# A change to a kernel

A Trainium2 kernel in raw Bass. Each change is traced through the code before it is run; then its result is given, and at the end why.

## The inputs

From the reference program:

~~~python
D_MODEL = 1024
BATCH = 1
SEQ = 512
DEPTH = 1
N_META = 16
BLOCK = 128
MLA_HEADS = 8
QK_NOPE = 64
QK_ROPE = 32
V_HEAD = 64
Q_LORA = 256
KV_LORA = 128
ROPE_THETA = 10000.0
MLA_WIDTH = MLA_HEADS * V_HEAD
CONV_CH = 512
CONV_K = 31
CONV_WIDTH = CONV_CH
MIX_WIDTH = MLA_WIDTH + CONV_WIDTH
IN_COLS = 2 * CONV_CH + Q_LORA + KV_LORA + QK_ROPE
N_KEYS = 128
N_EXPERTS = N_KEYS * N_KEYS
PEER_HEADS = 8
PEER_DK = 128
PEER_DK_HALF = PEER_DK // 2
PEER_TOPK = 16
PEER_CHUNK = 128
NORM_EPS = 1e-6
N_HEADS = 16
HEAD_DIM = 64
ATTN_WIDTH = N_HEADS * HEAD_DIM
KV_LATENT = 128
IDX_HEADS = 8
IDX_DIM = 64
TOPK_MAX = 256
Q_BLOCK = 128
RNN_WIDTH = 1024
RNN_BLOCKS = 16
RNN_BLOCK_DIM = RNN_WIDTH // RNN_BLOCKS
CONV_WIDTH_2 = 4
LRU_C = 8.0
SPLITS = (ATTN_WIDTH, KV_LATENT, IDX_HEADS * IDX_DIM, IDX_DIM, IDX_HEADS, ATTN_WIDTH, RNN_WIDTH, RNN_WIDTH, 2 * D_MODEL)
IN_WIDTH = sum(SPLITS)
_drawn_inputs = setup_inputs
def setup_inputs(seed=0):
    out = dict(first_inputs(seed))
    for name, value in second_inputs(seed + 1).items():
        if name != "x":
            out[name + "_2"] = value
    return out
def setup_inputs(seed=0):
    import zlib
    import numpy as np
    out = dict(_drawn_inputs(seed))
    spreads = {}
    factors = {'g_q': 3.404,
     'g_conv_ln': 2.803,
     'b_conv_ln': 3.157,
     'g_out_attn': 3.22,
     'g_out_conv': 3.092,
     'g_ffn_norm': 5.393,
     'norm_gain_2': 3.874,
     'b_merge_2': 28.15,
     'kv_norm_gain_2': 8.0,
     'idx_ln_gain_2': 5.772,
     'idx_ln_bias_2': 6.702,
     'conv_b_2': 7.345,
     'b_rg_a_2': 64.0,
     'b_rg_x_2': 64.0,
     'final_norm_gain_2': 31.141}
    for name, (base, spread) in spreads.items():
        noise = np.random.default_rng([zlib.crc32(name.encode()), seed]).standard_normal(out[name].shape)
        drawn = base * np.exp(spread * noise) if base else spread * noise
        out[name] = __import__('jax').numpy.asarray(drawn.astype(out[name].dtype))
    for name, factor in factors.items():
        out[name] = (out[name] * factor).astype(out[name].dtype)
    return out
~~~

## The kernel

This version passes the check below. Parts that the changes do not touch are left out, as marked.

~~~python
from contextlib import ExitStack
import numpy as np
import concourse.bass as bass
from concourse import mybir
F32 = mybir.dt.float32
F32R = mybir.dt.float32r
BF16 = mybir.dt.bfloat16
U32 = mybir.dt.uint32
ALU = mybir.AluOpType
ACT = mybir.ActivationFunctionType
AX = mybir.AxisListType
D = 1024
META = 16
S = 512
T = META + S
KT = D // 128
# ... lines 17 to 31 left out
SPILLED = 9
DENSE_AT = (0, 2, 4, 7, 9, 11, 14)
ORDER = []
for _n in range(N_GROUPS):
    _dense = sum(_n > _d for _d in DENSE_AT)
    ORDER.append(SPILLED + _dense if _n in DENSE_AT else _n - _dense)
# ... lines 38 to 43 stand in the diff
PADC = 14
QUADS = 8
HCOLS = 544
# ... lines 47 to 54 left out
def expert_steps():
    for i in range(8):
        yield "U", 0, i
    for n in range(N_GROUPS):
        for m in range(8):
            if n + 1 < N_GROUPS:
                if m == 0:
                    yield "U", n + 1, 0
                if m < 7:
# ... lines 64 to 71 stand in the diff
        if what == "V" or ORDER[n] >= SPILLED:
            crowded = what == "V" and n + 1 < N_GROUPS and ORDER[n + 1] < SPILLED
            cost.append(0 if (what, n) == ("U", 0) else 7 if crowded else 10)
            if (what, n, i) == ("V", N_GROUPS - 2, 3):
# ... lines 76 to 88 left out
        self.count, self.counts, self.planned = 0, {}, False
    def tell(self, *events):
        self.count += self.step
        for event in events:
            self.counts[event] = self.count
        return self.sem, self.step
    def at(self, *event):
        event = event[0] if len(event) == 1 else event
        return self.sem, self.counts[event] if self.planned else 1
class Plan:
    def step(self, *args, **kwargs):
        return self
    wait_ge = then_inc = dma_start = matmul = transpose = activation = copy = mul = sqrt = memset = step
    tensor_tensor = tensor_scalar = scalar_tensor_tensor = tensor_tensor_scan = tensor_reduce = step
    tensor_copy = reciprocal = max = max_index = match_replace = indirect_dma_start = step
# ... lines 104 to 110 stand in the diff
        s = Signal(ctx.enter_context(nc.semaphore(name)), step)
        signals.append(s)
        return s
    def sb(stack, name, shape, dt=F32):
        return stack.enter_context(nc.sbuf_tensor(name, shape, dt))
    banks = [ctx.enter_context(nc.psum_tensor(f"bank{i}", [128, 512], F32)) for i in range(4)]
    wide = [ctx.enter_context(nc.psum_tensor(f"wide{i}", [128, 1024], F32)) for i in range(2)]
    h = sb(ctx, "h", [128, KT, T])
    X = ExitStack()
    XH = sb(X, "XH", [128, KT, T], F32R)
    XL = sb(X, "XL", [128, KT, T], F32R)
    X.close()
    below_XH = sb(ctx, "below_XH", [128, KT, T])
    xtok = below_XH[:, :, 0:FETCH]
    below_XL = sb(ctx, "below_XL", [128, KT, T])
# ... lines 126 to 130 left out
    ident = cst[:, 0:128]
# ... lines 132 to 141 left out
    tmp = [sb(ctx, f"tmp{i}", [128, T]) for i in range(3)]
    sq = [sb(ctx, f"sq{i}", [128, T]) for i in range(2)]
    tmps = tmp + sq
    diag = sb(ctx, "diag", [128, 5, 128])
# ... lines 146 to 148 left out
    hx = [h[:, k, META:T] for k in range(KT)]
# ... lines 150 to 183 left out
    tapw = [PTall[:, 0:1024], Pall[:, 2 * T:2 * T + 1024],
            below_XH[:, :, :].rearrange("p k t -> p (k t)")[:, 2 * T:2 * T + 1024], flat_XL[:, T:T + 1024]]
    A.close()
    P = ExitStack()
    fetched = [sb(P, f"fetched{i}", [128, D]) for i in range(NEARLY)]
# ... lines 189 to 194 stand in the diff
    sv = sb(B, "sv", [128, 16, 16])
    siu = sb(B, "siu", [128, 16, 16], U32)
    sie = sb(B, "sie", [128, 16, 16], U32)
    code = sb(B, "code", [128, 2, 16], U32)
# ... lines 199 to 207 left out
    ijg = sb(B, "ijg", [128, 3, 128])
# ... lines 209 to 213 left out
    gs = [sb(B, f"gs{i}", [128, 128, 32]) for i in range(2)]
# ... lines 215 to 219 left out
    gates = ijg[:, 2, :].rearrange("p (h k) -> p h k", h=8)
    B.close()
    C = ExitStack()
    WTH = [sb(C, f"WTH{i}", [128, 8, REST], F32R) for i in range(2)]
    WTL = [sb(C, f"WTL{i}", [128, 8, REST], F32R) for i in range(2)]
# ... lines 225 to 284 left out
    def sum_of(bank, j, rows=128):
        return bank[0:rows, SUM_COLS * j:SUM_COLS * (j + 1)]
    def sums_of(bank, a, b, rows=128):
# ... lines 288 to 304 left out
    st_a = [signal(f"st_a{i}", 16) for i in range(3)]
    ld_g = [signal(f"ld_g{i}", 16) for i in range(3)]
    ld_a = [signal(f"ld_a{i}", 16) for i in range(5)]
    st_out = signal("st_out", 16)
    w_hi, w_lo, w_lo_dve = signal("w_hi"), signal("w_lo"), signal("w_lo_dve")
    gemm = signal("gemm")
# ... lines 311 to 328 left out
    qp_made, key_mm, routed, gate_exp = signal("qp_made"), signal("key_mm"), signal("routed"), signal("gate_exp")
    ijg_mm, ijg_made = signal("ijg_mm"), signal("ijg_made")
    hot, hot_gate, iota_out = signal("hot"), signal("hot_gate"), signal("iota_out")
    scat_mm, scat_out = signal("scat_mm"), signal("scat_out")
# ... lines 333 to 338 stand in the diff
    idx_out, idx_step, idx_mm = signal("idx_out"), signal("idx_step"), signal("idx_mm")
    relued, summed, topped = signal("relued"), signal("summed"), signal("topped")
# ... lines 341 to 347 left out
        signal(x) for x in ("lat_recip", "lat_norm", "lat_turned", "lat_o", "lat_gated"))
# ... lines 349 to 358 left out
    U_STEPS = [(n, i) for what, n, i in EXPERTS if what == "U"]
    U_AT = {ni: j for j, ni in enumerate(U_STEPS)}
    ROUTE_STEPS = 26
    bank_of = {}
# ... lines 363 to 369 stand in the diff
    def q_of(m):
# ... lines 371 to 377 stand in the diff
        return (w_lo_dve if on_vector(n) else w_lo).at(n)
    def buffer_of(row):
        if row < EARLY_PICKS:
            return row % NEARLY, row - NEARLY if row >= NEARLY else None
        x = row - EARLY_PICKS
        return x % NFETCH, row - NEARLY if x < NEARLY else row - NFETCH if x >= NFETCH else None
    def active(n, i):
        return (bank_of["U", 0, i] if n == 0 else tmps[U_AT[n, i] % 5])[:, 0:REST]
# ... lines 386 to 388 left out
    def tensor(pe):
# ... lines 390 to 402 left out
        def passes(o, s, xh, xl, a, b, x_ready, ks, shift, *told):
            for n, k in enumerate(ks):
                for sig, event in (x_ready(k) if x_ready else ()):
                    pe.wait_ge(*sig.at(event))
                c = (k + shift) * 128
                w1, w2 = wh[s][:, c:c + 128], wl[s][:, c:c + 128]
                x1, x2 = xh[:, k, a:b], xl[:, k, a:b]
                pe.matmul(o, w1, x1, start=n == 0, stop=False)
# ... lines 411 to 417 stand in the diff
            pe.wait_ge(*low_of(n))
# ... lines 419 to 425 stand in the diff
            for j, (a, m) in enumerate(tts):
                mm = pe.matmul(sum_of(bank, col + j, m), src[0:rows, a:a + m], ones[0:rows, 0:SUM_COLS],
                               start=first and j == 0, stop=last, skip_group_check=True)
            mm.then_inc(*sums.tell(name))
        def broadcast(name, n, bank):
            for j, (a, m) in enumerate(token_tiles(n)):
                pe.wait_ge(*spread.at(name, j))
                mm = pe.matmul(bank[:, a:a + m], ones[0:m, :], diag[0:m, j, 0:m], start=True, stop=True)
# ... lines 434 to 441 stand in the diff
        def first_products():
            bs = [[next_bank(("in", i, j), (z_out, ("in", i, j))) for j in range(2)] for i in range(2)]
            for i, k in [(0, 0)] + [(i, k + 1 - i) for k in range(KT - 1) for i in range(2)] + [(1, KT - 1)]:
# ... lines 445 to 504 left out
        def project_q(hd, bank=banks[2], key=2):
# ... lines 506 to 510 left out
        def project_k(pair, half, bank=banks[2], key=2):
# ... lines 512 to 515 left out
        def scores(n):
# ... lines 517 to 525 left out
            for a, b in [(0, min(cols, 512))] + ([(512, cols)] if cols > 512 else []):
                pe.matmul(wb[:, a:b], qb[:, qt * 128:qt * 128 + 128], kb[:, a:b], start=True, stop=False,
                          skip_group_check=True)
                da, db = max(a, d0), min(b, cols)
                mm = pe.matmul(wb[:, da:db], identb[:, :], cmaskb[:, da - d0:db - d0], start=False, stop=True,
                               skip_group_check=True)
            mm.then_inc(*scored.tell(n))
        def turn(n):
            qt = UNITS[n][1]
            P = Pb[n % 4]
# ... lines 536 to 541 left out
        def values(*units):
# ... lines 543 to 550 left out
            for i in range(qt):
                for v, pt, o in two:
                    pe.matmul(o, v[:, 1 + i, :], pt[:, i * 128:i * 128 + 128], start=False, stop=False,
                              skip_group_check=True)
            for n, (v, pt, o) in zip(units, two):
                pe.matmul(o, v[:, 1 + qt, :], pt[:, qt * 128:qt * 128 + 128], start=False, stop=True,
                          skip_group_check=True).then_inc(*valued.tell(n))
# ... lines 558 to 758 left out
        spilled = [0]
        def spill_steps():
            for n in range(SPILLED * 8):
# ... lines 762 to 765 left out
                bank_of["spill", n] = banks[b]
                w1s, w2s = wh[tile[0] % NSPLIT], wl[tile[0] % NSPLIT]
                for k in range(KT):
# ... lines 769 to 778 stand in the diff
                        spilled[0] += 1
                    stepped[0] += 1
                    yield
        stepped, steps_of_spills = [0], spill_steps()
        def spill():
            for _ in range(KT - stepped[0] % KT):
                next(steps_of_spills)
        def ahead(steps):
            while stepped[0] < min(steps, SPILLED * 8 * KT):
                next(steps_of_spills)
        def pick():
            pass
        drive_routing(route, spill, spilled, scatter, pick, ahead)
# ... lines 792 to 809 stand in the diff
        product(FH, FL, *full(("kx",), (idx_step, ("kx",))), x_ready=fresh_ready)
        pe.wait_ge(*h_added.at("rows"))
# ... lines 812 to 822 left out
        bank = next_bank("wx", (idx_out, ("wx",)))
# ... lines 824 to 828 left out
        bank = next_bank("mean", (idx_step, "centred"))
# ... lines 830 to 910 left out
        for what in ("q", "ga"):
# ... lines 912 to 966 left out
        def values2(n):
# ... lines 968 to 974 left out
            for i in range(qt + 1):
                mm = pe.matmul(o, ckv[:, i, :], ePT[n % 3][:, i * 128:i * 128 + 128], start=i == 0, stop=i == qt,
                               skip_group_check=True)
            mm.then_inc(*lat_mm.tell(("v", n)))
        def out_head(hd):
# ... lines 980 to 983 left out
            pe.matmul(PAIR[b0:b0 + 64, :], uv[:, hd, :], tmp[hd % 2][:, 0:512], start=True, stop=True,
                      skip_group_check=True).then_inc(*lat_mm.tell(("o", hd)))
# ... lines 986 to 1055 left out
        for m in range(5):
            product(mixed_high, mixed_low, *full(("out2", m), (h_added, ("out2", m))),
                    x_ready=mix2_ready if m == 0 else None)
# ... lines 1059 to 1076 left out
    def drive_routing(route, spill, spilled, scatter, pick, ahead=None):
        for tt in range(2):
# ... lines 1079 to 1088 left out
                pass
        picks = 10
# ... lines 1091 to 1112 stand in the diff
        tile = [0]
        def split_hi(n):
# ... lines 1115 to 1117 left out
            if n >= NSPLIT:
                act.wait_ge(*gemm.at("tile", n - NSPLIT))
            act.copy(wh[n % NSPLIT][:, :], wraw[n % NRAW][:, :]).then_inc(*w_hi.tell(n))
# ... lines 1121 to 1210 left out
        def soften(n):
# ... lines 1212 to 1215 left out
            act.activation(Pb[n % 4][:, 0:cols], wide[n % 2][:, 0:cols], ACT.Exp, bias=mx[n % 6][:, 0:1],
                           accum_out=mx[n % 6][:, 1:2]).then_inc(*softened.tell(n))
# ... lines 1218 to 1337 left out
        def scatter(t0):
            blk = t0 // 32
            def gate(q):
# ... lines 1341 to 1344 left out
            now = t0 // 4
# ... lines 1346 to 1348 left out
            for q in range(now, now + 2):
                act.wait_ge(*scat_mm.at(q))
                if blk > 1:
                    act.wait_ge(*st_g[blk % 2].at(blk - 2))
# ... lines 1353 to 1358 left out
        spilled = [0]
        def spill():
            n = spilled[0]
            spilled[0] += 1
            stream()
# ... lines 1364 to 1370 stand in the diff
            early[0] += 1
        drive_routing(route, spill, spilled, scatter, pick)
        for half in range(2):
            act.wait_ge(*routed.at(3, "replaced", half))
        act.copy(wide[0][:, :].rearrange("p (k d) -> p k d", k=KT), xtok).then_inc(*xtok_out.tell("psum"))
        act.wait_ge(*scat_mm.at(REST // 4 - 1))
        def final_squares(m):
            act.wait_ge(*h_added.at("V", N_GROUPS - 1, m))
# ... lines 1379 to 1386 left out
        made, product_no = [early[0]], [0]
        def picks_after():
            for _ in range(PICKS_AT[product_no[0]]):
# ... lines 1390 to 1402 stand in the diff
                if ORDER[n] >= SPILLED:
                    stream()
# ... lines 1405 to 1411 stand in the diff
                    weigh_hi(n, x)
                if ORDER[n] >= SPILLED:
                    picks_after()
                continue
            if i == 7 or n + 1 == N_GROUPS or ORDER[n + 1] >= SPILLED:
# ... lines 1417 to 1424 stand in the diff
                if i == 7:
                    warm_sqrt()
# ... lines 1427 to 1431 left out
        def high_parts(*ks):
            for k in ks:
                act.wait_ge(*scaled.at("two", k))
                act.copy(XH[:, k, 0:512], tmps[k % 5][:, 0:512]).then_inc(*x_hi.tell(("two", k)))
# ... lines 1436 to 1607 left out
    def vector(dve):
        def inverse_of(name, n, slot, after=None):
# ... lines 1610 to 1618 left out
        def diagonals(name, n, slot, after=None, ones_at=ident, factor=None):
# ... lines 1620 to 1634 left out
        def minus_high(lo, src, hi):
            return dve.tensor_tensor(lo, src, hi.bitcast(F32), ALU.subtract)
# ... lines 1637 to 1869 left out
            dve.tensor_tensor(qp[:, k, :], bank_of["qp", k][:, :], rb[:, 0:512], ALU.mult).then_inc(*qp_made.tell(k))
# ... lines 1871 to 1876 left out
        def route(tt):
# ... lines 1878 to 1947 left out
            dve.scalar_tensor_tensor(selq[:, 2, :], sf, 72.0, selq[:, 0, :], ALU.is_ge,
                                     ALU.mult).then_inc(*routed.tell((tt, "in last row")))
            dve.wait_ge(*routed.at(tt, "in last row"))
            dve.scalar_tensor_tensor(selu[:, 0, :], selq[:, 1, :], 128.0, selq[:, 2, :], ALU.max,
                                     ALU.add).then_inc(*routed.tell((tt, "code of a")))
# ... lines 1953 to 1957 left out
            dve.tensor_tensor(selu[:, 1, :], selq[:, 0, :], selq[:, 1, :],
                              ALU.add).then_inc(*routed.tell((tt, "chosen")))
            si4 = sie[:, :, :].rearrange("p (h q) a -> p h q a", q=2)
            if tt == 1:
# ... lines 1962 to 1967 stand in the diff
            for q in range(2):
                if q:
                    dve.wait_ge(*routed.at(tt, "index", 0))
# ... lines 1971 to 1978 left out
                dve.tensor_reduce(ijg[:, q, :], coded.rearrange("p (k a) -> p k a", a=16), AX.X,
                                  ALU.min).then_inc(*routed.tell((tt, "index", q)))
# ... lines 1981 to 1986 left out
            if tt == 0:
                dve.tensor_tensor(egate.rearrange("p (h k) -> p h k", h=8), gates,
                                  sm[:, 1, :].unsqueeze(2).to_broadcast([128, 8, 16]),
                                  ALU.mult).then_inc(*routed.tell((0, "gates")))
                dve.scalar_tensor_tensor(eidx, ijg[:, 0, :], 128.0, ijg[:, 1, :], ALU.mult,
                                         ALU.add).then_inc(*routed.tell((0, "experts")))
                return
            dve.tensor_tensor(gates, gates, sm[:, 1, :].unsqueeze(2).to_broadcast([128, 8, 16]),
                              ALU.mult).then_inc(*routed.tell((tt, "gates")))
            yield
# ... lines 1997 to 2007 stand in the diff
                    for x in range(2):
                        dve.tensor_tensor(hots[3][x], iota_psum.unsqueeze(1).to_broadcast([128, 4, 128]),
# ... lines 2010 to 2015 stand in the diff
        def spill():
            spilled[0] += 1
        made = [0]
        def pick():
# ... lines 2020 to 2032 stand in the diff
            if what == "u":
                if s == 0:
                    dve.wait_ge(*xtok_out.at("sbuf"))
                if s == EARLY_PICKS:
                    dve.wait_ge(*xtok_out.at("psum"))
                row3 = flat.rearrange("p (k d) -> p k d", k=KT)
# ... lines 2039 to 2044 stand in the diff
                                  ALU.mult).then_inc(*picked.tell(("v", 0)))
            else:
                dve.wait_ge(*picked.at("v", s - 1))
                dve.scalar_tensor_tensor(wide[1][:, :], flat, eweight[:, s:s + 1], wide[1][:, :], ALU.mult,
                                         ALU.add).then_inc(*picked.tell(("v", s)))
        drive_routing(route, spill, spilled, scatter, pick)
        product_no = [0]
# ... lines 2052 to 2057 left out
        for what, n, i in EXPERTS:
            if what == "U":
# ... lines 2060 to 2065 left out
                if ORDER[n] < SPILLED:
                    dve.wait_ge(*ld_a[j % 5].at(j))
                else:
                    dve.wait_ge(*gelued.at(n, i))
                if i == 0:
                    dve.wait_ge(*ld_g[n % 2].at(n))
                if n == 0 and i == 4:
                    dve.wait_ge(*ld_g[2].at("rest"))
# ... lines 2074 to 2080 stand in the diff
            split_lo(W_EXP + product_no[0] + 2)
            if n == N_GROUPS - 1 and i > 0:
                scaled_lo(FL[:, i - 1, :], hx[i - 1], gg[:, i - 1:i], FH[:, i - 1, :], i - 1, "fresh")
            if n == N_GROUPS - 1 and i > 1:
# ... lines 2085 to 2097 stand in the diff
        dve.tensor_scalar(st[:, 2, 0:4], sums_of(wide[0], 0, 4), 1.0 / D, EPS, ALU.mult,
                          ALU.add).then_inc(*mean.tell(("fin", 0)))
        dve.tensor_scalar(st[:, 0, 0:4], sums_of(wide[0], 4, 8), 1.0 / D, None, ALU.mult).then_inc(*mean.tell(("part", 0)))
        dve.wait_ge(*mean.at("part", 0))
        dve.scalar_tensor_tensor(st[:, 0, 0:4], st[:, 2, 0:4], EPS, st[:, 0, 0:4], ALU.mult,
                                 ALU.add).then_inc(*mean.tell(("fin2", 0)))
# ... lines 2104 to 2306 left out
        def out_tokens(x, *groups):
            dve.wait_ge(*bcast.at("end", x))
            for a, b in groups:
                tokens = h[:, a:b, META + 256 * x:META + 256 * x + 256]
# ... lines 2311 to 2323 left out
    def gpsimd(pool):
        tile = [0]
        def minus_high(lo, src, hi):
            return pool.tensor_tensor(lo, src, hi.bitcast(F32), ALU.subtract)
# ... lines 2328 to 2395 left out
        def splits_of(name, tiles, a=0):
            for k in range(KT):
                if k in tiles:
                    stream()
                if k % 3 != 1:
                    pool.wait_ge(*x_hi.at(name, k))
                    minus_high(XL[:, k, a:512], tmps[k % 5][:, a:512],
                               XH[:, k, a:512]).then_inc(*x_lo_pool.tell((name, k)))
# ... lines 2404 to 2408 left out
        def scatter(t0):
            pass
        spilled = [0]
# ... lines 2412 to 2417 stand in the diff
        def fetch(upto):
            while rows[0] < min(upto, len(ROWS)):
                row = rows[0]
                what, s = ROWS[row]
                buf, before = buffer_of(row)
                if row == EARLY_PICKS + NEARLY:
                    pool.wait_ge(*scat_mm.at(REST // 4 - 1))
                    for i in range(2):
                        pool.wait_ge(*st_g[i].at(BLOCKS - 2 + i))
                if row == 0:
# ... lines 2428 to 2435 stand in the diff
            made[0] += 1
            fetch(min(made[0] + 3, EARLY_PICKS))
        drive_routing(route, spill, spilled, scatter, pick)
        product_no = [0]
        for what, n, i in EXPERTS:
            if what == "V" or ORDER[n] >= SPILLED:
# ... lines 2442 to 2448 stand in the diff
        stream(2)
        splits_of("two", (2, 5))
        stream(2)
        stream()
        for c in range(8):
            stream(2 if c < 7 else 1)
            pool.wait_ge(*hg_hi.at(c))
            minus_high(hgl[:, c, :], grs[c % 2][:, 0:512], hgh[:, c, :]).then_inc(*hg_lo.tell(c))
            stream()
        stream(8 + 24)
        for c in range(7):
            pool.wait_ge(*x_hi.at("og", c))
            minus_high(XL[:, c, 0:512], gated_of(c), XH[:, c, 0:512]).then_inc(*x_lo_pool.tell(("og", c)))
        stream(8)
        stream(8)
    def sync(sp):
# ... lines 2465 to 2493 left out
        def shift(c):
# ... lines 2495 to 2501 left out
            if c == 3:
                sp.wait_ge(*gemm.at("tile", W_OUT - 1))
# ... lines 2504 to 2512 left out
        sp.wait_ge(*gemm.at("out", 0, 0))
        sp.dma_start(ky[:, :, :], keys).then_inc(*ld_ky.tell("ky"))
        stream(4 + 8)
# ... lines 2516 to 2525 stand in the diff
            n = spilled[0]
# ... lines 2527 to 2533 stand in the diff
        def load_group(n):
            for a, b, sem, event in ((0, 4, ld_g[0], 0), (4, 8, ld_g[2], "rest")) if n == 0 else ((0, 8, ld_g[n % 2], n),):
                i0 = ORDER[n] * 8
                if n > 1:
                    sp.wait_ge(*gated.at(n - 2, 7))
                sp.dma_start(gr[n % 2][:, :, a * 32:b * 32], gdram[:, :, i0 + a:i0 + b, :].rearrange(
                    "p b i t -> p b (i t)")).then_inc(*sem.tell(event))
        loaded = [0]
        for what, n, i in EXPERTS:
# ... lines 2543 to 2545 left out
            if (n, i) == (0, 2):
                for x in range(2):
                    sp.wait_ge(*st_g[x].at(BLOCKS - 2 + x))
                for x in range(SPILLED * 8 - 3, SPILLED * 8):
                    sp.wait_ge(*st_a[x % 3].at(x))
                load_group(0)
            while loaded[0] < len(SPILL_STEPS) and SPILL_STEPS[loaded[0]] <= U_AT[n, i] + 3:
                j = SPILL_STEPS[loaded[0]]
# ... lines 2554 to 2560 stand in the diff
            if i == (3 if n == 0 else 0) and n + 1 < N_GROUPS:
                load_group(n + 1)
        stream(3)
        sp.wait_ge(*bcast.at("fin2"))
        sp.dma_start(uv[:, :, :], w_uv).then_inc(*ld_uv.tell("uv"))
        sp.dma_start(rg[:, :, :, :], w_rg).then_inc(*ld_rg.tell("rg"))
        stream(3 + 24 + 8)
        sp.wait_ge(*masked.at(3))
        sp.dma_start(uk[:, :, :], w_uk).then_inc(*ld_uk.tell("uk"))
        stream(40)
        for x in range(2):
            for a, b in OUT_GROUPS[x]:
                sp.wait_ge(*h_added.at("y", a, x))
# ... lines 2574 to 2611 left out
def layouts(a):
# ... lines 2613 to 2618 left out
    first = [w_in[:, 1024:1280], w_in[:, 1280:1408], rope]
# ... lines 2620 to 2623 left out
    U = a["peer_u"][0].reshape(128, 128, 8, 128).transpose(0, 3, 2, 1).reshape(16, 8, 128, 1024)
    V = a["peer_v"][0].reshape(16, 8, 128, 8, 128).transpose(0, 3, 2, 1, 4).reshape(16, 8, 128, 1024)
    parts += [U[i] for i in range(SPILLED)]
    for what, n, i in expert_steps():
# ... lines 2628 to 2687 left out
~~~

## The check

Each version is built for the chip and then run in the instruction-level simulator with its race detector on. The run must end, and the outputs must be finite and agree with the reference within bounds. A version can fail by a data race, a semaphore race, a deadlock, NaN or inf, wrong values, a read of memory that it has not written, or a refusal by the build. The simulator fills memory that was never written with NaN and refuses most reads of bytes that still belong to an earlier tile. The race detector takes semaphore waits and drains, with what follows from them, as order. Queue order serves between TensorE's matmuls and transposes, except in the row-tile case below; on another engine it does not order a compute instruction's write after an earlier compute instruction's read, whatever the distance. It also counts as data races, when nothing orders them, two engines on one PSUM bank and 32-partition quadrant, reads included; two matmuls from different row tiles of one tiling mode into one bank and quadrant; and two Pool instructions in which different Q7 cores both read or both write the same 16 partitions, the cores being counted from each operand's start partition. A wait on an engine's compute instruction covers its earlier compute instructions. Most reads of SBUF or PSUM bytes last written under another tensor's name are refused, padding included.

## Change 1, to the kernel above

~~~diff
--- before.py
+++ after.py
@@ -38,6 +38,8 @@
 FETCH = 128
 REST = S - FETCH
 BLOCKS = REST // 32
+EXTRA = 8
+SHARED = 128 // EXTRA
 EARLY_PICKS, LEAD, NEARLY, NFETCH = 42, 4, 3, 6
 NCAND = 80
 NRAW, NSPLIT = 4, 3
@@ -64,8 +66,10 @@
                     yield "U", n + 1, m + 1
             yield "V", n, m
 def fetch_picks():
-    picks = [("u", s) for s in range(128)] + [("gelu", 0), ("gate", 0)] + [("v", s) for s in range(128)]
-    return picks
+    late = [("v", s) for s in range(128)]
+    extra = [("u2", s) for s in range(EXTRA)]
+    picks = [("u", s) for s in range(128)] + [("gelu", 0), ("tokens", 0), ("gate", 0)] + late[0:8] + extra
+    return picks + [("gelu2", 0)] + late[8:12] + [("gate2", 0)] + late[12:] + [("v2", s) for s in range(EXTRA)]
 def fetch_schedule():
     cost, last = [], 0
     for what, n, i in expert_steps():
@@ -104,7 +108,8 @@
 def build_program(nc, hT, wstream, gains, consts, trig, w_uq, w_ukv, keys, w_uk, w_uv, w_rg, u_rows, v_rows, out):
     gdram = nc.dram_tensor("g_scratch", (128, BLOCKS, 128, 32), F32, kind="Internal").ap()
     hdram = nc.dram_tensor("hc_scratch", (4, 128, HCOLS), F32, kind="Internal").ap()
-    adram = nc.dram_tensor("a_scratch", (128, SPILLED * 8, REST), F32, kind="Internal").ap()
+    adram = nc.dram_tensor("a_scratch", (128, SPILLED * 8, REST - EXTRA), F32, kind="Internal").ap()
+    edram = nc.dram_tensor("e_scratch", (EXTRA, SHARED, 3, EXTRA), F32, kind="Internal").ap()
     ctx = ExitStack()
     signals = []
     def signal(name, step=1):
@@ -189,6 +194,10 @@
     iota_psum = wide[1][:, 0:128]
     eidx = diag[:, 0, :].bitcast(U32)
     egate, eact, eweight = diag[:, 1, :], diag[:, 2, :], diag[:, 3, :]
+    shared = diag[:, 4, 0:3 * EXTRA]
+    eidx2, eact2, eweight2, token_of = (diag[:, 4, (3 + x) * EXTRA:(4 + x) * EXTRA] for x in range(4))
+    eidx2 = eidx2.bitcast(U32)
+    sums2 = below_XL[:, :, 0:FETCH]
     B = ExitStack()
     ky = sb(B, "ky", [128, 8, 128])
     qp = sb(B, "qp", [128, 8, 512])
@@ -333,6 +342,8 @@
     gelued = signal("gelued")
     gated, wt_hi, wt_lo = signal("gated"), signal("wt_hi"), signal("wt_lo")
     xtok_mm, xtok_out = signal("xtok_mm"), signal("xtok_out")
+    st_e, ld_e = signal("st_e", 16), signal("ld_e", 16)
+    gates_blank = signal("gates_blank")
     ld_row = [signal(f"ld_row{i}", 16) for i in range(NFETCH)]
     picked, row_gelu, row_sum_out, row_sum_mm = (
         signal(x) for x in ("picked", "row_gelu", "row_sum_out", "row_sum_mm"))
@@ -363,7 +374,9 @@
     lam = gn[:, GCOL["lam"]:GCOL["lam"] + 8]
     PICKS = fetch_picks()
     PICKS_AT = fetch_schedule()
-    ROWS = [what for what in PICKS if what[0] in ("u", "v")]
+    ROWED = ("u", "v", "u2", "v2")
+    ROWS = [what for what in PICKS if what[0] in ROWED]
+    TOKENS_AT = next(x for x in range(len(PICKS_AT)) if sum(PICKS_AT[:x + 1]) > PICKS.index(("tokens", 0)) - EARLY_PICKS) + 2
     SPILL_STEPS = [j for j, (n, i) in enumerate(U_STEPS) if ORDER[n] < SPILLED]
     def qlr_of(hd):
         return qT[:, hd // 2 - 1 + hd % 2, :] if hd // 2 % 2 else qlr[hd % 2][:, :]
@@ -371,7 +384,7 @@
         return sq[0][:, 0:512] if m == 0 else rb[:, 0:512] if m == 1 else qT[:, m, :]
     def hots_at(t0):
         q = t0 // 4
-        return list(range(q if q == 0 else q + 2, min(q + 4, REST // 4)))
+        return list(range(q if q == EXTRA // 4 else q + 2, min(q + 4, REST // 4)))
     def on_vector(n):
         return n < 3 or W_EXP + 10 <= n < W_IDX and n % 2 == 1
     def low_of(n):
@@ -411,7 +424,7 @@
                 pe.matmul(o, w1, x2, start=False, stop=False)
                 m = pe.matmul(o, w2, x1, start=False, stop=n == len(ks) - 1)
             m.then_inc(*gemm.tell(*told))
-        def product(xh, xl, chunks, names, freed, x_ready=None):
+        def product(xh, xl, chunks, names, freed, x_ready=None, at=0):
             n = tile[0]
             tile[0] += 1
             pe.wait_ge(*w_hi.at(n))
@@ -419,7 +432,7 @@
             bs = [next_bank(name, *f) for name, f in zip(names, freed)]
             for j, ((a, b), bank) in enumerate(zip(chunks, bs)):
                 end = [("tile", n)] if j == len(chunks) - 1 else []
-                passes(bank[:, 0:b - a], n % NSPLIT, xh, xl, a, b, x_ready if j == 0 else None, range(KT), 0,
+                passes(bank[:, at:at + b - a], n % NSPLIT, xh, xl, a, b, x_ready if j == 0 else None, range(KT), 0,
                        names[j], *end)
         def ones_sums(src, n, bank, col, first, name, rows=128, last=False):
             tts = token_tiles(n)
@@ -434,8 +447,8 @@
             mm.then_inc(*bcast.tell(name))
         FULL = [(0, 512)]
         full = lambda name, *freed: (FULL, [name], [freed])
-        later = lambda name, *freed: ([(FETCH, S)], [name], [freed])
-        weighted = lambda name, *freed: ([(0, REST)], [name], [freed])
+        later = lambda name, *freed: ([(FETCH + EXTRA, S)], [name], [freed])
+        weighted = lambda name, *freed: ([(EXTRA, REST)], [name], [freed])
         halves_of = lambda name, *freed: (CH, [(*name, 0), (*name, 1)], [[(s, (*e, j)) for s, e in freed] for j in (0, 1)])
         def first_ready(k):
             return (x_hi, ("in", k)), (x_lo_dve, ("in", k))
@@ -769,10 +782,10 @@
                     if n == 0:
                         for sig, event in ffn_ready(k):
                             pe.wait_ge(*sig.at(event))
-                    o, c = banks[b][:, 0:REST], k * 128
-                    pe.matmul(o, w1s[:, c:c + 128], XH[:, k, FETCH:S], start=k == 0, stop=False)
-                    pe.matmul(o, w1s[:, c:c + 128], XL[:, k, FETCH:S], start=False, stop=False)
-                    mm = pe.matmul(o, w2s[:, c:c + 128], XH[:, k, FETCH:S], start=False, stop=k == KT - 1)
+                    o, c = banks[b][:, EXTRA:REST], k * 128
+                    pe.matmul(o, w1s[:, c:c + 128], XH[:, k, FETCH + EXTRA:S], start=k == 0, stop=False)
+                    pe.matmul(o, w1s[:, c:c + 128], XL[:, k, FETCH + EXTRA:S], start=False, stop=False)
+                    mm = pe.matmul(o, w2s[:, c:c + 128], XH[:, k, FETCH + EXTRA:S], start=False, stop=k == KT - 1)
                     if k == KT - 1:
                         mm.then_inc(*gemm.tell(("spill", n), ("tile", tile[0])))
                         tile[0] += 1
@@ -792,18 +805,30 @@
         ring[0] += -ring[0] % 4
         def wt_ready(n):
             return lambda i: ((wt_hi, (n, i)), (wt_lo, (n, i)))
+        product_no = [0]
         for what, n, i in EXPERTS:
             if what == "U":
-                if ORDER[n] >= SPILLED:
-                    product(XH, XL, *later(("U", n, i), (wt_lo if n == 0 else gelued, (n, i))))
+                if ORDER[n] < SPILLED:
+                    continue
+                product(XH, XL, *later(("U", n, i), (wt_lo if n == 0 else gelued, (n, i))), at=EXTRA)
             else:
                 product(WTH[n % 2], WTL[n % 2], *weighted(("V", n, i), (h_added, ("V", n, i))),
-                        x_ready=wt_ready(n) if i == 0 else None)
+                        x_ready=wt_ready(n) if i == 0 else None, at=EXTRA)
+            if product_no[0] == TOKENS_AT:
+                pe.wait_ge(*picked.at("tokens", 0))
+                for k in range(KT):
+                    mm = pe.transpose(wide[0][:, k * 128:k * 128 + 128], xtok[:, k, :], ident)
+                mm.then_inc(*xtok_mm.tell("extra"))
+            product_no[0] += 1
+            if what == "V":
                 if (n, i) == (N_GROUPS - 2, 6):
                     pe.wait_ge(*row_sum_out.at("sbuf"))
                     pe.wait_ge(*picked.at("u", 127))
                     for k in range(KT):
-                        mm = pe.transpose(wide[0][:, k * 128:k * 128 + 128], xtok[:, k, :], ident)
+                        pe.transpose(wide[0][:, k * 128:k * 128 + 128], xtok[:, k, :], ident)
+                    for k in range(KT):
+                        mm = pe.matmul(wide[1][:, k * EXTRA:k * EXTRA + EXTRA], sums2[:, k, :], token_of, start=True,
+                                       stop=True, skip_group_check=True)
                     mm.then_inc(*row_sum_mm.tell("all"))
         def fresh_ready(k):
             return (x_hi, ("fresh", k)), (x_lo_dve, ("fresh", k))
@@ -1091,22 +1116,24 @@
         for tt in range(1, 4):
             steps = route(tt + 1) if tt < 3 else iter(())
             done = 0
-            for n in range(16):
+            begin = EXTRA // 8 if tt == 1 else 0
+            for n in range(begin, 16):
                 base, count = ((30, 15), (45, 14), (59, 13))[tt - 1]
+                now, whole = n + 1 - begin, 16 - begin
                 if n == 15:
                     if ahead:
-                        ahead(KT * base + KT * count * 31 // 32)
+                        ahead(KT * base + KT * count * (2 * whole - 1) // (2 * whole))
                     for _ in steps:
                         pass
-                while spilled[0] < base + count * (n + 1) // 16:
+                while spilled[0] < base + count * now // whole:
                     spill()
                 if ahead:
-                    ahead(KT * base + KT * count * (n + 1) // 16)
+                    ahead(KT * base + KT * count * now // whole)
                 scatter((tt - 1) * 128 + n * 8)
-                while picks < (10, 18, 26)[tt - 1] + (8, 8, 16)[tt - 1] * (n + 1) // 16:
+                while picks < (10, 18, 26)[tt - 1] + (8, 8, 16)[tt - 1] * now // whole:
                     pick()
                     picks += 1
-                while done < ROUTE_STEPS * (n + 1) // 15:
+                while done < ROUTE_STEPS * now // (whole - 1):
                     next(steps, None)
                     done += 1
     def scalar(act):
@@ -1364,7 +1391,7 @@
             act.wait_ge(*gemm.at("spill", n))
             if n > 2:
                 act.wait_ge(*st_a[n % 3].at(n - 3))
-            act.activation(tmp[n % 3][:, 0:REST], bank_of["spill", n][:, 0:REST],
+            act.activation(tmp[n % 3][:, EXTRA:REST], bank_of["spill", n][:, EXTRA:REST],
                            ACT.Gelu).then_inc(*gelued.tell(("spill", n)))
         early = [0]
         def pick():
@@ -1390,13 +1417,16 @@
                 if PICKS[made[0]][0] == "gelu":
                     act.wait_ge(*picked.at("u", 127))
                     act.activation(eweight, eact, ACT.Gelu).then_inc(*row_gelu.tell("all"))
+                if PICKS[made[0]][0] == "gelu2":
+                    act.wait_ge(*picked.at("u2", EXTRA - 1))
+                    act.activation(eweight2, eact2, ACT.Gelu).then_inc(*row_gelu.tell("extra"))
                 made[0] += 1
             product_no[0] += 1
         def weigh_hi(n, i):
             act.wait_ge(*gated.at(n, i))
             if n > 1:
                 act.wait_ge(*gemm.at("V", n - 2, 7))
-            act.copy(WTH[n % 2][:, i, :], active(n, i)).then_inc(*wt_hi.tell((n, i)))
+            act.copy(WTH[n % 2][:, i, EXTRA:], active(n, i)[:, EXTRA:]).then_inc(*wt_hi.tell((n, i)))
         for what, n, i in EXPERTS:
             j = U_AT.get((n, i))
             if what == "U":
@@ -1405,7 +1435,8 @@
                     act.wait_ge(*gemm.at("U", n, i))
                     if n > 0:
                         act.wait_ge(*wt_lo.at(*U_STEPS[j - 5]))
-                    act.activation(active(n, i), bank_of["U", n, i][:, 0:REST], ACT.Gelu).then_inc(*gelued.tell((n, i)))
+                    act.activation(active(n, i)[:, EXTRA:], bank_of["U", n, i][:, EXTRA:REST],
+                                   ACT.Gelu).then_inc(*gelued.tell((n, i)))
                 elif i > 0:
                     stream()
                 for x in ((), (), (0,), (1,), (2, 3), (4,), (5,), (6, 7))[i] if n == 0 else (i,):
@@ -1417,8 +1448,9 @@
                 stream()
             picks_after()
             if (n, i) == (N_GROUPS - 2, 5):
-                act.wait_ge(*picked.at("v", 127))
-                act.copy(xtok, wide[1][:, :].rearrange("p (k d) -> p k d", k=KT)).then_inc(*row_sum_out.tell("sbuf"))
+                act.wait_ge(*picked.at("v2", EXTRA - 1))
+                act.copy(xtok, wide[1][:, :].rearrange("p (k d) -> p k d", k=KT))
+                act.copy(sums2, wide[0][:, :].rearrange("p (k d) -> p k d", k=KT)).then_inc(*row_sum_out.tell("sbuf"))
                 act.wait_ge(*row_sum_out.at("sbuf"))
                 identity("second")
             if n == N_GROUPS - 1 and i > 0:
@@ -1962,6 +1994,8 @@
                 dve.wait_ge(*routed.at(0, "experts"))
             if tt > 1:
                 dve.wait_ge(*ijg_mm.at(tt - 1))
+            if tt == 2:
+                dve.wait_ge(*st_e.at(2))
             dve.tensor_tensor(gates, tv[:, :, :], tv[:, :, 0:1].to_broadcast([128, 8, 16]),
                               ALU.subtract).then_inc(*routed.tell((tt, "shifted")))
             dve.wait_ge(*routed.at(tt, "chosen"))
@@ -1997,11 +2031,11 @@
             yield
         def scatter(t0):
             for q in hots_at(t0):
-                if q == 0:
+                if q == EXTRA // 4:
                     dve.wait_ge(*iota_out.at("psum"))
-                if q % 32 == 0:
+                if q == EXTRA // 4 or q % 32 == 0:
                     dve.wait_ge(*ijg_made.at(1 + q // 32))
-                if q > 3:
+                if q > 3 + EXTRA // 4:
                     dve.wait_ge(*scat_mm.at(q - 4))
                 places = ijgT[:, 0:2, 4 * q:4 * q + 4].unsqueeze(3)
                 if q % 4 == 3:
@@ -2010,6 +2044,12 @@
                                           places[:, x].to_broadcast([128, 4, 128]),
                                           ALU.is_equal).then_inc(*hot.tell((q, x), q))
                 else:
+                    if q == 33:
+                        dve.wait_ge(*ld_e.at("all"))
+                        dve.scalar_tensor_tensor(eidx2, shared[:, 0:EXTRA], 128.0, shared[:, EXTRA:2 * EXTRA], ALU.mult,
+                                                 ALU.add).then_inc(*routed.tell((1, "experts")))
+                        dve.tensor_reduce(token_of, ident.rearrange("p (t a) -> p t a", a=SHARED), AX.X,
+                                          ALU.add).then_inc(*routed.tell((1, "token")))
                     dve.tensor_tensor(hots[q % 4][2], iota_psum.unsqueeze(1).unsqueeze(1).to_broadcast([128, 2, 4, 128]),
                                       places.to_broadcast([128, 2, 4, 128]), ALU.is_equal).then_inc(*hot.tell(q))
         spilled = [0]
@@ -2020,13 +2060,24 @@
             what, s = PICKS[made[0]]
             early = made[0] < EARLY_PICKS
             made[0] += 1
-            if what == "gelu":
+            if what in ("gelu", "gelu2"):
+                return
+            if what == "tokens":
+                dve.wait_ge(*xtok_out.at("psum"))
+                dve.tensor_tensor(*(x[:, :, a:a + w].rearrange("p k (t a) -> p k t a", a=n).to_broadcast(
+                    [128, KT, EXTRA, SHARED]) for x, a, w, n in
+                    ((below_XH, 0, FETCH, SHARED), (XH, FETCH, EXTRA, 1), (XL, FETCH, EXTRA, 1))),
+                    ALU.add).then_inc(*picked.tell(("tokens", 0)))
+                return
+            if what == "gate2":
+                dve.wait_ge(*row_gelu.at("extra"))
+                dve.tensor_tensor(eweight2, eweight2, shared[:, 2 * EXTRA:], ALU.mult).then_inc(*picked.tell("weights2"))
                 return
             if what == "gate":
                 dve.wait_ge(*row_gelu.at("all"))
                 dve.tensor_tensor(eweight, eweight, egate, ALU.mult).then_inc(*picked.tell("weights"))
                 return
-            row = s + (128 if what == "v" else 0)
+            row = ROWS.index((what, s))
             buf = buffer_of(row)[0]
             dve.wait_ge(*ld_row[buf].at(row))
             flat = fetched[buf][:, :]
@@ -2039,6 +2090,18 @@
                 tokens = xtok if early else wide[0][:, :].rearrange("p (k d) -> p k d", k=KT)
                 dve.scalar_tensor_tensor(row3, row3, 1.0, tokens, ALU.mult, ALU.mult,
                                          accum_out=eact[:, s:s + 1]).then_inc(*picked.tell(("u", s)))
+            elif what == "u2":
+                if s == 0:
+                    dve.wait_ge(*xtok_mm.at("extra"))
+                dve.scalar_tensor_tensor(flat, flat, 1.0, wide[0][:, :], ALU.mult, ALU.mult,
+                                         accum_out=eact2[:, s:s + 1]).then_inc(*picked.tell(("u2", s)))
+            elif what == "v2" and s == 0:
+                dve.wait_ge(*picked.at("weights2"))
+                dve.tensor_scalar(wide[0][:, :], flat, eweight2[:, 0:1], None, ALU.mult).then_inc(*picked.tell(("v2", 0)))
+            elif what == "v2":
+                dve.wait_ge(*picked.at("v2", s - 1))
+                dve.scalar_tensor_tensor(wide[0][:, :], flat, eweight2[:, s:s + 1], wide[0][:, :], ALU.mult,
+                                         ALU.add).then_inc(*picked.tell(("v2", s)))
             elif s == 0:
                 dve.wait_ge(*picked.at("weights"))
                 dve.tensor_scalar(wide[1][:, :], flat, eweight[:, 0:1], None,
@@ -2074,7 +2137,8 @@
                 dve.tensor_tensor(u, u, gr[n % 2][:, :, i * 32:i * 32 + 32], ALU.mult).then_inc(*gated.tell((n, i)))
                 for x in ([i - 1] if n == 0 and 0 < i else []) + ([i] if n > 0 or i == 7 else []):
                     dve.wait_ge(*wt_hi.at(n, x))
-                    minus_high(WTL[n % 2][:, x, :], active(n, x), WTH[n % 2][:, x, :]).then_inc(*wt_lo.tell((n, x)))
+                    minus_high(WTL[n % 2][:, x, EXTRA:], active(n, x)[:, EXTRA:],
+                               WTH[n % 2][:, x, EXTRA:]).then_inc(*wt_lo.tell((n, x)))
                 if ORDER[n] >= SPILLED and n > 0:
                     picks_after()
                 continue
@@ -2085,13 +2149,15 @@
                 add_square(tmp[0][:, 0:512], sq[0][:, 0:512], "fin", i - 1)
                 add_square(tmp[1][:, 0:512], sq[1][:, 0:512], "fin2", i - 1)
             dve.wait_ge(*gemm.at("V", n, i))
-            dve.tensor_tensor(hx[i][:, FETCH:S], bank_of["V", n, i][:, 0:REST], hx[i][:, FETCH:S],
+            dve.tensor_tensor(hx[i][:, FETCH + EXTRA:S], bank_of["V", n, i][:, EXTRA:REST], hx[i][:, FETCH + EXTRA:S],
                               ALU.add).then_inc(*h_added.tell(("V", n, i)))
             picks_after()
             if (n, i) == (N_GROUPS - 2, 7):
                 dve.wait_ge(*row_sum_mm.at("all"))
                 first = h[:, :, META:META + FETCH]
-                dve.tensor_tensor(first, wide[0][:, :].rearrange("p (k t) -> p k t", k=KT), first,
+                dve.tensor_tensor(first, wide[0][:, :].rearrange("p (k t) -> p k t", k=KT), first, ALU.add)
+                next_ones = h[:, :, META + FETCH:META + FETCH + EXTRA]
+                dve.tensor_tensor(next_ones, wide[1][:, 0:KT * EXTRA].rearrange("p (k t) -> p k t", k=KT), next_ones,
                                   ALU.add).then_inc(*h_added.tell("rows"))
         scaled_lo(FL[:, 7, :], hx[7], gg[:, 7:8], FH[:, 7, :], 7, "fresh")
         dve.wait_ge(*sums.at("fin2"))
@@ -2412,6 +2478,9 @@
         def spill():
             spilled[0] += 1
             stream()
+            if spilled[0] == 2:
+                pool.wait_ge(*gemm.at("qp", 7))
+                pool.memset(gs[0][:, :, 0:EXTRA], 0.0).then_inc(*gates_blank.tell("all"))
             if spilled[0] == 14:
                 fetch(NEARLY)
         rows, made = [0], [0]
@@ -2428,8 +2497,11 @@
                     pool.wait_ge(*routed.at(0, "experts"))
                 if before is not None:
                     pool.wait_ge(*picked.at(*ROWS[before]))
-                pool.indirect_dma_start(fetched[buf][:, :], None, u_rows if what == "u" else v_rows,
-                                        bass.IndirectOffsetOnAxis(ap=eidx[:, s:s + 1], axis=0)).then_inc(
+                if (what, s) == ("u2", 0):
+                    pool.wait_ge(*routed.at(1, "experts"))
+                pool.indirect_dma_start(fetched[buf][:, :], None, u_rows if what in ("u", "u2") else v_rows,
+                                        bass.IndirectOffsetOnAxis(ap=(eidx if what in ("u", "v") else eidx2)[:, s:s + 1],
+                                                                  axis=0)).then_inc(
                                             *ld_row[buf].tell(row))
                 rows[0] += 1
         def pick():
@@ -2442,7 +2514,7 @@
                 stream()
                 for _ in range(PICKS_AT[product_no[0]]):
                     made[0] += 1
-                    fetch(sum(p[0] in ("u", "v") for p in PICKS[:made[0] + LEAD]))
+                    fetch(sum(p[0] in ROWED for p in PICKS[:made[0] + LEAD]))
                 if (what, n, i) == ("U", 0, 4):
                     fetch(EARLY_PICKS + LEAD)
                 product_no[0] += 1
@@ -2516,10 +2588,20 @@
         def route(tt):
             for _ in range(25):
                 yield
+            if tt == 1:
+                sp.wait_ge(*routed.at(1, "gates"))
+                for c in range(3):
+                    sp.dma_start(edram[:, :, c, :],
+                                 ijg[0:EXTRA, c, :].rearrange("t (a s) -> t a s", a=SHARED)).then_inc(*st_e.tell(c))
         def scatter(t0):
+            if t0 == 64:
+                sp.wait_ge(*st_e.at(2))
+                sp.dma_start(shared, edram.rearrange("t a c s -> (t a) (c s)")).then_inc(*ld_e.tell("all"))
             if t0 % 32 == 24:
                 blk = t0 // 32
                 sp.wait_ge(*scat_out.at(t0 // 4 + 1))
+                if blk == 0:
+                    sp.wait_ge(*gates_blank.at("all"))
                 sp.dma_start(gdram[:, blk, :, :], gs[blk % 2][:, :, :]).then_inc(*st_g[blk % 2].tell(blk))
         spilled = [0]
         def spill():
@@ -2527,7 +2609,7 @@
             spilled[0] += 1
             stream()
             sp.wait_ge(*gelued.at("spill", n))
-            sp.dma_start(adram[:, n, :], tmp[n % 3][:, 0:REST]).then_inc(*st_a[n % 3].tell(n))
+            sp.dma_start(adram[:, n, :], tmp[n % 3][:, EXTRA:REST]).then_inc(*st_a[n % 3].tell(n))
         def pick():
             pass
         drive_routing(route, spill, spilled, scatter, pick)
@@ -2554,7 +2636,7 @@
                 if j > 12:
                     sp.wait_ge(*wt_hi.at(*U_STEPS[j - 5]))
                     sp.wait_ge(*wt_lo.at(*U_STEPS[j - 5]))
-                sp.dma_start(tmps[j % 5][:, 0:REST], adram[:, loaded[0], :]).then_inc(*ld_a[j % 5].tell(j))
+                sp.dma_start(tmps[j % 5][:, EXTRA:REST], adram[:, loaded[0], :]).then_inc(*ld_a[j % 5].tell(j))
                 loaded[0] += 1
             if ORDER[n] >= SPILLED:
                 stream()
~~~

### Trace

1. Hunks in order.
- Constants: EXTRA = 8, SHARED = 16.
- `fetch_picks`: adds tokens, u2, gelu2, gate2, v2; 277 picks, 272 rows.
- DRAM: `adram` width 376; new `edram` (8,16,3,8).
- Views: `shared` = `diag[:,4,0:24]`; `eidx2`, `eact2`, `eweight2`, `token_of` at columns 24..56; `sums2` on `below_XL`.
- Signals `st_e`, `ld_e` (step 16), `gates_blank`.
- `ROWS`, `TOKENS_AT`, `hots_at` start at q = 2.
- `product(at=)`, `later`, `weighted`, spill matmuls: bank columns 8..384.
- PE: extra transposes into `wide[0]`; `sums2` matmuls into `wide[1]`.
- `drive_routing`: tt = 1 starts at n = 1.
- ACT: Gelu and `weigh_hi` narrowed; gelu2; second copy to `sums2`.
- DVE: wait on `st_e`; shifted scatter waits; q = 33 block; new picks; `h` adds.
- Pool: memset of `gs[0][:,:,0:8]`; u2/v2 fetches.
- SP: `edram` stores and load; narrowed spill DMAs.

2. Routing loop. For tt = 1: whole = 15, now = 1..15, t0 = 8..120. At now = 15 the spill target is 30 + 15 = 45, the next base; picks reach 18; the first `ahead` at n = 15 uses 29/30. `hots_at(8)` = [2,3,4,5], `hots_at(16)` = [6,7]. The wait `scat_mm.at(q-4)` now begins at q = 6, needing q = 2, the first scatter that exists. ACT's scatter covers q = 2,3 at t0 = 8. The PE scatter and most of lines 1341 to 1358 are left out.

3. Narrowed widths. `later`: 136..512 is 376 wide into bank columns 8..384. `weighted`: 8..384, same columns. `adram` rows are 376 wide on store and load. `hx[i][:,136:512]` matches. These agree.

4. The gate multiply is unchanged: `dve.tensor_tensor(u, u, gr[...], ALU.mult)`. The line defining `u` falls just before the hunk and is left out; it was not altered, and `gr[n%2][:, :, i*32:i*32+32]` is 12 × 32 = 384 wide, so `u` still spans columns 0..384 of `active(n, i)`. Who writes columns 0..8? For n > 0 the buffer is `tmps[j%5]`, a long-lived named tensor of T columns written by earlier phases, so the bytes are stale but written under the same name. For n = 0 it is a PSUM bank written by earlier full products over 0..512. Stale values times the zeroed gate columns give zero; nothing downstream reads columns 0..8, since `weigh_hi` and `minus_high` start at EXTRA. A stale inf in `tmps` would give NaN there, which the printed lines do not suggest.

5. Gate zeros. `gs[0][:,:,0:8]` is memset by Pool at spill 2 after `gemm.at("qp", 7)`, which ends the last use of XH-side products before stack B is reused in that range; the exact earlier owners of those bytes are left out. SP waits `gates_blank` before storing block 0, so the store reads written bytes. ACT writes tokens 8..32 of block 0, disjoint; block 2 writes columns 0..8 after `st_g[0].at(0)`, which follows the memset.

6. `edram`. SP waits `routed.at(1,"gates")`, covering the earlier index reductions, then three stores on `st_e` count 16, 32, 48. Both waiters use `st_e.at(2)` = 48, the full total, so no partial count satisfies them. DVE's route 2 waits 48 before overwriting `gates`, and its index writes come later in program order behind that wait. Is SP's wait reachable? SP's `route(1)` runs in the first `for tt in range(2)` loop; DVE's route 1 needs no later SP work that the printed lines show. The load at t0 = 64 waits 48; partition (t a), columns (c s): 128 × 24, matching `shared`.

7. Does the load into `diag[:,4,0:24]` race? Slot 4 is used by `broadcast` with five token tiles, in T-wide norms. Those PE reads precede `gemm "out"`, on which SP waited before loading `ky`. Later `diagonals` for "fin2" use four tiles or follow `h_added "rows"`, which follows `row_sum_mm`. Ordered.

8. q = 33 block. `hots_at(120)` = [32,33]; 33 % 4 = 1, the else branch. DVE waits `ld_e`, writes `eidx2` = i·128 + j and `token_of`[p,t] = 1 for p//16 = t. `ident` is a constant. PE reads `token_of` after `row_sum_out`, which follows DVE's v2 7. Pool waits `routed.at(1,"experts")` before the u2 fetch.

9. Tokens pick, index 129. It overwrites `below_XH[:,:,0:128]` (`xtok`). Earlier readers: ACT's copy, covered by `xtok_out "psum"`; DVE's early u picks, which read `xtok`. Those are same-engine reads, so a semaphore chain is needed: Pool waits `picked` of row 39..41 before fetching rows 42..44, DVE waits `ld_row` of those rows. Covered. XH, XL reads are float32r; the passing code reads `hi.bitcast(F32)`, here the operands are not bitcast, and the Trainium skill does not say whether such a read is refused. The output goes through `to_broadcast` at its own shape. Both inputs start at partition 0.

10. Extra transposes into `wide[0]`. PE waits `picked "tokens"`, which covers DVE's u 127 read of `wide[0]`. ACT's write of `wide[0]` is covered through `xtok_out "psum"`. Deadlock? TOKENS_AT is two products after the pick's product; u2 0 is pick 139, ten picks later, about one product (costs 7 or 10). DVE at product x+1 or x+2 waits `xtok_mm "extra"`, issued after PE product x+2. PE product x+2 needs weights split and a freed bank from product x−2. If x+2 is the first V of a group it needs `wt_lo` of all eight; `expert_steps` puts U(n+1,7) before V(n,6), so these arrive two products earlier in DVE order. `split_lo(product_no+2)` on DVE runs at the start of V step x for tile x+2. Close; PE's product numbering counts V and dense U, like ACT's and Pool's. No cycle is shown.

11. v2 into `wide[0]`. v2 0 writes after DVE's u2 reads; wait `weights2` covers earlier DVE instructions. v2 s chains on s−1. v 8 after gelu2 and so on keep their chain. `eweight2` in-place multiply waits `row_gelu "extra"`.

12. End. ACT waits v2 7, covering v 127. It copies `wide[1]` to `xtok` (PE's read of it ended before `xtok_mm "extra"`, chained through DVE) and `wide[0]` to `sums2`. Are the 277 − 42 picks all scheduled by product (N−2, 5)? The remainder of `fetch_schedule` is left out. `sums2` writes `below_XL`; its other views are left out. PE waits `row_sum_out`, then transposes into `wide[0]` and matmuls into `wide[1]` columns 0..64: each is a single `start=True, stop=True` write on disjoint columns, and the Trainium skill's PSUM page states that `first_mm` clears bits, not data. Result [d, t] = Σp sums2[p,d]·token_of[p,t], the per-token sum. DVE adds to tokens 128..136, disjoint from the V adds at 136..512.

13. Weighing. No certain fault appears in the printed lines. Possible ones, in order met: build refusal of the float32r reads; a race on `gs[0]` bytes; a cycle at TOKENS_AT; the schedule length. The riskiest new access is the Pool memset on reused stack bytes, closed by `pool.wait_ge(*gemm.at("qp", 7))`. The version is expected to pass, with modest confidence.

Verdict before the run: it passes the check (chance of passing: 57 in 100).

### Result

The version passed the check.

## Why change 1 passed

A near version read memory that it had not written, or went out of bounds:

~~~text
RuntimeError: Attempt to read data for sbuf tensor gs0 (id: 80) accessed memory that's potentially conflicting with
  - GH (line 120, 
~~~

From that version to this one:

~~~diff
--- before.py
+++ after.py
@@ -344,4 +344,5 @@
     xtok_mm, xtok_out = signal("xtok_mm"), signal("xtok_out")
     st_e, ld_e = signal("st_e", 16), signal("ld_e", 16)
+    gates_blank = signal("gates_blank")
     ld_row = [signal(f"ld_row{i}", 16) for i in range(NFETCH)]
     picked, row_gelu, row_sum_out, row_sum_mm = (
@@ -2478,4 +2479,7 @@
             spilled[0] += 1
             stream()
+            if spilled[0] == 2:
+                pool.wait_ge(*gemm.at("qp", 7))
+                pool.memset(gs[0][:, :, 0:EXTRA], 0.0).then_inc(*gates_blank.tell("all"))
             if spilled[0] == 14:
                 fetch(NEARLY)
@@ -2597,4 +2601,6 @@
                 blk = t0 // 32
                 sp.wait_ge(*scat_out.at(t0 // 4 + 1))
+                if blk == 0:
+                    sp.wait_ge(*gates_blank.at("all"))
                 sp.dma_start(gdram[:, blk, :, :], gs[blk % 2][:, :, :]).then_inc(*st_g[blk % 2].tell(blk))
         spilled = [0]
~~~

The place that could most easily break is the block 0 gate store, `sp.dma_start(gdram[:, blk, :, :], gs[blk % 2][:, :, :])`, which reads all 32 token columns of `gs0`. With `begin = EXTRA // 8 if tt == 1 else 0` the first scatter is t0 = 8, so ScalarE writes quads from q = 2 on, that is from token 8 on, which leaves columns 0:8 out; the write itself is among the left-out lines. The kernel before the change started at t0 = 0, which covered them.

The deciding rule is the check's, seen in the message: most reads of bytes last written under another tensor's name are refused. The near version lacked the fill and stopped on `gs0` conflicting with `GH`; the message does not name the reader, but this store reads those columns, and the only wait on `gates_blank` stands before it.

Here `pool.memset(gs[0][:, :, 0:EXTRA], 0.0)` writes those bytes under the name `gs0`, behind `gemm.at("qp", 7)`, and `sp.wait_ge(*gates_blank.at("all"))` holds the store until the fill completes. Block 2 rewrites `gs[0]` only after `st_g[blk % 2].at(blk - 2)`, which follows the store.

On a chip the stale columns would likely be harmless, since `weigh_hi` and `minus_high` read from `EXTRA:` onward (not run).

The trace in hindsight. Step 5 decided it: the memset and the `gates_blank` wait, the lines the near version lacked.

Step 10 is false in "about one product (costs 7 or 10)": it reads `cost` as picks per product, but the lines that turn `cost` into `PICKS_AT` are left out. The 235 late picks face 172 products up to `("V", N_GROUPS - 2, 3)`; spread over them, ten picks span several products, so "x+1 or x+2" is unsupported too.

Steps 2, 4, 5, 7 and 12 rested on left-out lines; step 5's account of what `gemm.at("qp", 7)` covers was a guess, and the earlier owner is `GH`.

The run settles, for the build and simulator only: the float32r reads are accepted, `TOKENS_AT` forms no cycle, all 277 picks get scheduled, and the memset raises no race.

To carry over. When a change makes a producer loop skip the first columns of a buffer, check every reader that still spans the whole buffer, DMA stores included. Where such a reader is not narrowed too, the skipped bytes need, for most reads, a write under that tensor's name, ordered before the read.
